# A change to a kernel

A Trainium2 kernel in raw Bass. Each change is traced through the code before it is run; then its result is given, and at the end why.

## The inputs

From the reference program:

~~~python
D_MODEL = 1024
BATCH = 1
SEQ = 256
DEPTH = 1
CHUNK = 64
Q_BLOCK = 128
SB_HEADS = 8
SB_HEAD_DIM = 64
SB_WIDTH = SB_HEADS * SB_HEAD_DIM
RW_HEADS = 8
RW_HEAD_DIM = 64
RW_WIDTH = RW_HEADS * RW_HEAD_DIM
W_LORA = 64
A_LORA = 64
G_LORA = 128
GN_EPS = RW_HEAD_DIM * 1e-5
N_BRANCH = 2
SB_COLS = 3 * SB_WIDTH
RW_COLS = 3 * RW_WIDTH + W_LORA + A_LORA + G_LORA
GATE_COLS = N_BRANCH * D_MODEL
IN_COLS = SB_COLS + RW_COLS + GATE_COLS
D_FF = ((8 * D_MODEL + 3 * 256 - 1) // (3 * 256)) * 256
RMS_EPS = 1e-6
D_MIX = D_MODEL
POOL_WIDTH = D_MIX // 4
POOL_WINDOWS = (2, 4, 8, 16)
N_POOL_GROUPS = len(POOL_WINDOWS)
POOL_GROUP_DIM = POOL_WIDTH // N_POOL_GROUPS
SSD_WIDTH = D_MIX - POOL_WIDTH
SSD_HEAD_DIM = 64
SSD_HEADS = SSD_WIDTH // SSD_HEAD_DIM
SSD_GROUPS = 4
SSD_HEADS_PER_GROUP = SSD_HEADS // SSD_GROUPS
SSD_STATE = 128
SSD_CONV = 4
SSD_CHUNK = 128
SSD_CONV_DIM = SSD_WIDTH + 2 * SSD_GROUPS * SSD_STATE
N_EXPERT_GROUPS = 4
EXPERTS_PER_GROUP = 8
TOP_K = 2
def setup_inputs(seed=0):
    out = dict(first_inputs(seed))
    for name, value in second_inputs(seed + 1).items():
        if name != "x":
            out[name + "_2"] = value
    return out
def setup_inputs(seed=0):
    import zlib
    import numpy as np
    out = dict(_drawn_inputs(seed))
    spreads = {}
    factors = {'lnx_b': 3.911, 'conv_b_2': 3.17, 'b_group_2': 8.0, 'b_router_2': 4.998, 'd_skip_2': 3.068}
    for name, (base, spread) in spreads.items():
        noise = np.random.default_rng([zlib.crc32(name.encode()), seed]).standard_normal(out[name].shape)
        drawn = base * np.exp(spread * noise) if base else spread * noise
        out[name] = __import__('jax').numpy.asarray(drawn.astype(out[name].dtype))
    for name, factor in factors.items():
        out[name] = (out[name] * factor).astype(out[name].dtype)
    return out
~~~

## The kernel

This version passes the check below. Parts that the changes do not touch are left out, as marked.

~~~python
import numpy as np
import concourse.bass as bass
from concourse import mybir
from contextlib import ExitStack
F32 = mybir.dt.float32
F32R = mybir.dt.float32r
U8 = mybir.dt.uint8
I32 = mybir.dt.int32
ALU = mybir.AluOpType
ACT = mybir.ActivationFunctionType
AX = mybir.AxisListType
P = 128
# ... lines 13 to 15 left out
KD = D // P
# ... lines 17 to 241 left out
        w, first, last = width[name]
# ... lines 243 to 252 left out
def build(nc, A, out):
    BANK = plan_banks()
    ctx = ExitStack()
    with ctx:
        sems = {}
        def S(name):
            if name not in sems:
                sems[name] = ctx.enter_context(nc.semaphore(name))
            return sems[name]
# ... lines 262 to 380 left out
        for c, last in enumerate((("qk", 1), ("qk", 3), ("v", 1))):
# ... lines 382 to 392 left out
        stream("sb_out", [(0, cols(A["w_sb_out"][0], 0, D))], ("sem", "sb_used", 1))
# ... lines 394 to 401 left out
        for c in range(n_down):
            stream(("down", c), [(0, cols(A["w_ffn_down"][0][DOWN_K[c] * P:DOWN_K[c + 1] * P, :], 0, D))],
                   ("dn", 1, 1) if c == n_down - 1 else ("sem", "down_used", c + 1))
# ... lines 405 to 414 left out
        for n, (key, parts, last) in enumerate(W):
# ... lines 416 to 433 left out
            parts = [p for q, p, _ in W if q == key][0]
            return SLOTS[key][0], sum(src.shape[1] * src.shape[2] for _, src in parts)
        def high_of(n):
            return (hi_rw if n < N_RW else hi)[n % 3]
        def parts_view(key, pattern, **dims):
            n = split_at[key]
            r, words = split_words(n)
            return [x.rearrange(pattern, **dims) for x in (high_of(n)[:, 0:words], ring_lo[:, r, 0:words])]
        def low_part(eng, n, c0, c1):
            r, _ = split_words(n)
            return eng.tensor_tensor(ring_lo[:, r, c0:c1], ring[:, r, c0:c1], high_of(n)[:, c0:c1].bitcast(F32), ALU.subtract)
        def consumed(eng, last):
            if last[0] == "sem":
                eng.wait_ge(S(last[1]), last[2])
            else:
                filled(eng, last)
        WHOLE_NORM = {0: 1, 1: 2, 2: 3, 6: 4}
        EP = EXPERTS // 2
        LEADING = 4
        w13_full = [S(f"w13_full{c}") for c in range(KD // 2)]
        w2_full = [[S(f"w2_full{q}{c}") for c in range(KE // 2)] for q in range(2)]
        base = ring[:, :, :].rearrange("p r w -> p (r w)")
        w13s = [[x.rearrange("p (k c) -> p k c", k=4) for x in two]
                for two in ([base[:, n * SLOT:(n + 1) * SLOT] for n in range(2)], [B(f"ew13_{n}") for n in range(2)])]
        w2s = [[[base[:, 2 * SLOT + c * SLOT // 2:2 * SLOT + (c + 1) * SLOT // 2] for c in range(2)], [B(f"ew2_{4 + c}") for c in range(2)]],
               [[B(f"ew2_{2 * x + c}") for c in range(2)] for x in range(2)]]
        w2s = [[[c.rearrange("p (k c) -> p k c", k=2) for c in x] for x in q] for q in w2s]
        w13_d = A["w13_2"][0].rearrange("e (p k) c -> p e k c", p=P)
        w2_d = A["w2_2"][0].rearrange("e (p k) c -> p e k c", p=P)
        x_tok = A["x"][0].rearrange("(i p) d -> p i d", p=P)
        out_tok = out[0].rearrange("(i p) d -> p i d", p=P)
        block = ctx.enter_context(nc.Block())
        @block.sync
        def _(sp):
            sp.dma_start(xres[:, :, :], x_tok).then_inc(S("x_in"), 16)
            def parameters(t):
                a = 0
                for name, r in PAR[t]:
                    src = A[name].rearrange("x y z -> (x y z)") if len(A[name].shape) == 3 else \
                        A[name].rearrange("x y -> (x y)")
                    sp.dma_start(parrow[a:a + r, t, :], src.rearrange("(r c) -> r c", c=P)).then_inc(S(f"par_in{t}"), 16)
                    a += r
            parameters(0)
            sp.dma_start(con[:, 0:P], A["consts"][:, 0:P]).then_inc(S("ident_in"), 16)
            freed_by = {}
            def bcast(dst, src, n):
                return sp.dma_start(dst, src.partition_broadcast(P)).then_inc(S(n), 16)
            for n, (key, parts, last) in enumerate(W):
                r = n % RING
                if n == 2:
                    sp.dma_start(con[:, P:NCONST], A["consts"][:, P:NCONST]).then_inc(S("con_in"), 16)
                    for t in range(1, NPAR):
                        parameters(t)
                if n == 3:
                    sp.dma_start(wua[0:64, :], A["w_up"][0]).then_inc(S("small_in"), 16)
                    sp.dma_start(wua[64:128, :], A["a_up"][0]).then_inc(S("small_in"), 16)
                    sp.dma_start(gup[:, :], A["g_up"][0]).then_inc(S("small_in"), 16)
                    sp.dma_start(B("lvlf"), A["levels"]).then_inc(S("lvl_in"), 16)
                if key == ("ada", 0):
                    bcast(g1, A["b_ada_2"][0, 2 * D:3 * D], "gate_in")
                    bcast(g2, A["b_ada_2"][0, 5 * D:6 * D], "gate_in")
                    sp.dma_start(b_perm, A["b_ada_2"][0, 3 * D:5 * D].rearrange("(s p k) -> p s k", s=2, k=KD)
                                 ).then_inc(S("gate_in"), 16)
                if key == ("ada", 3):
                    bcast(dtb, A["dt_bias_2"][0], "router_in")
                    sp.dma_start(wgr[:, :, 0:EG], A["w_group_2"][0].rearrange("(p k) c -> p k c", p=P)).then_inc(S("router_in"), 16)
                    sp.dma_start(wgr[:, :, EG:36], A["w_router_2"][0].rearrange("(p k) c -> p k c", p=P)).then_inc(S("router_in"), 16)
                    bcast(rbias[:, 0:EG], A["b_group_2"][0], "router_in")
                    bcast(rbias[:, EG:36], A["b_router_2"][0], "par2_in")
                    bcast(alog, A["a_log_2"][0], "par2_in")
                    bcast(dsk, A["d_skip_2"][0], "par2_in")
                if r in freed_by:
                    consumed(sp, freed_by[r])
                for c0, src in parts:
                    k, w = src.shape[1], src.shape[2]
                    dst = ring[:, r, c0:c0 + k * w].rearrange("p (k c) -> p k c", k=k)
                    sp.dma_start(dst, src).then_inc(slot_full[r], 16)
                freed_by[r] = last
            def load_w13(p, c, x):
                e = p * 2 + x
# ... lines 514 to 519 stand in the diff
                             w2_d[:, bass.ds(e, 1), 2 * c:2 * c + 2, :].rearrange("p e k c -> p (e k) c")
                             ).then_inc(w2_full[q][c], 16)
            sp.wait_ge(S("gms"), NT)
            drained(sp, ("pm",))
            for x in (1, 0):
                if x == 0:
                    for c in range(KE // 2):
                        for y in range(2):
# ... lines 528 to 534 stand in the diff
            def next_w13(p):
                for c in range(KD // 2):
# ... lines 537 to 551 stand in the diff
                    next_w13(it * 2 + (LEADING + 1 + q))
                    next_w2(it * 2 + (LEADING + q), q, it * 4 + 2 * (LEADING + q))
            for i in range(NT):
                for n in range(2):
                    if (i, n) != (1, 1):
                        sp.wait_ge(S("y_out"), 2 * i + n + 1)
                        sp.dma_start(out_tok[:, i, n * 512:(n + 1) * 512], xres[:, i, n * 512:(n + 1) * 512]).then_inc(S("stored"), 16)
            sp.wait_ge(S("stored"), 16 * 2 * NT)
        @block.tensor
        def _(pe):
            mm = nc.tensor.matmul
            ident = K("ident")
            def keep_busy(ps, n):
                for _ in range(n):
                    mm(ps[:, 0:512], ident, con[:, 0:512], start=True, stop=True)
            def norm_transposes(s):
                for kk in range(4):
                    ps = write(pe, ("hT", s, kk))
                    if kk == 0:
                        keep_busy(ps, (0, 7)[s])
                    for k2 in range(2):
                        for i in range(NT):
                            if kk == 0 and k2 == 0:
                                pe.wait_ge(S("xn"), 2 * s + i + 1)
                            k = 2 * kk + k2
                            last = nc.tensor.transpose(ps[:, (k2 * NT + i) * P:(k2 * NT + i + 1) * P],
                                                       xn[s][:, i, k * P:(k + 1) * P], ident)
                    last.then_inc(*full(("hT", s, kk)))
            def normed(s, k):
                if k % 2 == 0:
                    drained(pe, ("hT", s, k // 2))
            def feature_major(key, wkey, m0, m_in_slot, first=None):
                ps = write(pe, key)
                w = slot_view(wkey, KD)
                for j in range(2):
                    for k in range(KD):
                        if first is not None and j == 0:
                            normed(first, k)
                        c = (m_in_slot + j) * P
                        last = mm(ps[:, j * SEQ:(j + 1) * SEQ], w[:, k, c:c + P], hT[:, k, :],
                                  start=(k == 0), stop=(k == KD - 1))
                last.then_inc(*full(key))
            def token_major(key, wkey, i, lhs, nk=KD):
                ps = write(pe, key)
                w = slot_view(wkey, nk)
                for k in range(nk):
                    last = mm(ps[:, 0:512], lhs[k][:, i * P:(i + 1) * P], w[:, k, 0:512],
                              start=(k == 0), stop=(k == nk - 1))
                last.then_inc(*full(key))
            def halved(key):
                n = split_at[key]
                if n < BY_TWO:
                    pe.wait_ge(S("low"), n + 1)
                else:
                    pe.wait_ge(S("in2_low"), 2 * (n - BY_TWO) + 2)
            def by_parts(ps, a, b, start, stop):
                mm(ps, a[0], b[0], start=start, stop=False)
                mm(ps, a[0], b[1], start=False, stop=False)
                return mm(ps, a[1], b[0], start=False, stop=stop)
            def token_major_by_parts(key, wkey, i, high, low, ready):
                ps = write(pe, key)
                w = parts_view(wkey, "p (k c) -> p k c", k=KD)
                for k in range(KD):
                    ready(k)
                    last = by_parts(ps[:, 0:512], [x(k)[:, i * P:(i + 1) * P] for x in (high, low)], [x[:, k, :] for x in w],
                                    k == 0, k == KD - 1)
                last.then_inc(*full(key))
            def feature_major_by_parts(key, wkey, m_in_slot, x_hi, x_lo):
                ps = write(pe, key)
                w = parts_view(wkey, "p (k c) -> p k c", k=KD)
                for h in range(2):
                    c = (m_in_slot + h) * P
                    for k in range(KD):
                        last = by_parts(ps[:, h * SEQ:(h + 1) * SEQ], [x[:, k, c:c + P] for x in w], (x_hi[:, k, :], x_lo[:, k, :]),
                                        k == 0, k == KD - 1)
                last.then_inc(*full(key))
            pe.wait_ge(S("ident_in"), 16)
            def to_columns(t):
                rows = sum(r for _, r in PAR[t])
                pe.wait_ge(S(f"par_in{t}"), 16 * len(PAR[t]))
# ... lines 632 to 654 left out
            def spread(name, sem):
                pe.wait_ge(S(sem), 1)
# ... lines 657 to 1111 left out
            ada_chunk(8)
            for i in range(NT):
                pe.wait_ge(S("ys"), i + 1)
                for a in range(2):
                    transposes(("mt", i, a), [(c, ys[:, i, (4 * a + c) * P:(4 * a + c + 1) * P])
                                              for c in range(4 if a == 0 else 2)])
                if i == 0:
                    ada_sum(8)
                    drained(pe, ("pm",))
                else:
                    ada_chunk(9)
                for a in range(2):
                    drained(pe, ("mt", i, a))
                for n in range(2):
                    arrived(pe, ("out2", n))
                    token_major(("mx", i, n), ("out2", n), i, [mixT[:, k, :] for k in range(KD)])
                    if (i, n) == (1, 0):
                        ada_sum(9)
            def last_transposes(i):
                for c in range(4):
                    ps = write(pe, ("x5", i, c))
                    if c == 0:
                        pe.wait_ge(S("xn"), 6 + i + 1)
                    for k2 in range(2):
                        k = 2 * c + k2
                        last = nc.tensor.transpose(ps[:, k2 * P:(k2 + 1) * P], xn[3][:, i, k * P:(k + 1) * P], ident)
                    last.then_inc(*full(("x5", i, c)))
            last_transposes(0)
            pe.wait_ge(S("router_in"), 16 * 4)
            logits = write(pe, ("rt",))
            for i in range(NT):
                for k in range(KD):
                    if k % 2 == 0:
                        drained(pe, ("x5", i, k // 2))
                    last = mm(logits[:, i * 64:i * 64 + 36], hT[:, k, i * P:(i + 1) * P], wgr[:, k, :], start=(k == 0),
                              stop=(k == KD - 1))
                if i == 0:
                    keep_busy(write(pe, ("x5", 1, 0)), 2)
                    last_transposes(1)
            last.then_inc(*full(("rt",)))
            ps = write(pe, ("rk",))
            keep_busy(ps, 5)
            pe.wait_ge(S("chosen"), 1)
            sel = rtb[4][:, 0:NT * EXPERTS].rearrange("p (i c) -> p i c", i=NT)
            for n, terms in enumerate(((("strict", 0),), (("ones", 0), ("strict", 1)), (("ones", 0), ("ones", 1)))):
                for j, (name, i) in enumerate(terms):
                    last = mm(ps[:, n * EXPERTS:(n + 1) * EXPERTS], K(name), sel[:, i, :], start=(j == 0),
                              stop=(j == len(terms) - 1))
            last.then_inc(*full(("rk",)))
            spare_bank = (BANK["rk",][0] + 1) % 8
            pe.wait_ge(bank_free[spare_bank], max(t for bb, t in BANK.values() if bb == spare_bank) + 1)
            keep_busy(bank[spare_bank], 2)
            for b in range(8):
                uses = max(t for bb, t in BANK.values() if bb == b) + 1
                pe.wait_ge(bank_free[b], uses)
            def clear_sums():
                pe.wait_ge(S("zero"), 1)
                for b in range(4):
                    mm(bank[b][:, 0:512], rs[0:1, 0:1].to_broadcast([1, P]), gtmp[0:1, 0:512], start=True, stop=False,
                       skip_group_check=True)
            def residual_sums():
                pe.wait_ge(S("x_new"), 6)
                for i in range(NT):
                    for n in range(2):
                        mm(bank[2 * i + n][:, 0:512], ident, xres[:, i, n * 512:(n + 1) * 512], start=True, stop=False,
                           skip_group_check=True)
            def gather(half, b0):
                for k in range(4 * half, 4 * half + 4):
                    b = bank[b0 + (k % 4) // 2]
                    for i in range(NT):
                        for x in (x_hi, x_lo):
                            last = mm(b[:, (k % 2) * SEQ:(k % 2 + 1) * SEQ], x[:, i, k * P:(k + 1) * P], one[:, i, :],
                                      start=(i == 0 and x is x_hi), stop=(i == NT - 1 and x is x_lo))
                    if k % 2:
                        last.then_inc(S("gathered"), 1)
            def both(b, x):
                return bank[b][x * CAP:(x + 1) * CAP, 0:512]
            def hidden(p, q, quads):
                pe.wait_ge(S("hg"), quads * 4)
                if not isinstance(p, int) or p > 0:
# ... lines 1192 to 1203 stand in the diff
                for f in range(KE):
                    last = nc.tensor.transpose(bank[6][:, f * P:(f + 1) * P], ac[:, 0, f * P:(f + 1) * P], ident)
                last.then_inc(S("turns"), 1)
            def turn_weights(q, quads):
                pe.wait_ge(S("onew"), quads)
                for i in range(NT):
                    last = nc.tensor.transpose(bank[7][:, i * P:(i + 1) * P], onew[:, i, q, :], ident)
                last.then_inc(S("w_turns"), 1)
            def expert_out(p, q, turn):
                pe.wait_ge(S("ac_turned"), p + 1)
                for c in range(KE // 2):
                    pe.wait_ge(w2_full[q][c], turn * 32 + 32)
                    for n in range(2):
                        for f in (2 * c, 2 * c + 1):
                            for x in range(2):
                                last = mm(both(4 + n, x), acT[:, 0, f, x * CAP:(x + 1) * CAP],
                                          w2s[q][x][f // 2][:, f % 2, n * 512:(n + 1) * 512], start=(f == 0), stop=(f == KE - 1))
                        if c == KE // 2 - 1 and n == 0:
                            last.then_inc(S("y_first"), 1)
                    last.then_inc(S("w2_used"), 1)
            def combine(p):
                pe.wait_ge(S("y_low"), p * 2 + 2)
                pe.wait_ge(S("w_turned"), p + 1)
                for i in range(NT):
                    for n in range(2):
                        for y in (y_hi[n], y_lo[:, n, :]):
                            last = mm(bank[2 * i + n][:, 0:512], oneT[:, i * P:(i + 1) * P], y, start=False, stop=False,
                                      skip_group_check=True)
                    if isinstance(p, int) and p == EP - 1:
                        last.then_inc(S("summed"), 1)
            pe.wait_ge(S("x_split"), NT)
            pe.wait_ge(S("one"), 1)
            gather(0, 4)
            gather(1, 6)
            pe.wait_ge(S("crowded"), 1)
            many = pe.value_load(crowded[0:1, 0:1])
            with pe.If(many < 1):
                hidden(0, 0, 1)
                residual_sums()
                turn_ac(0)
                turn_weights(0, 1)
                expert_out(0, 0, 0)
                with pe.Fori(0, EP // 2 - 1) as it:
                    p = it * 2 + 1
                    hidden(p, 1, it + 1)
                    pe.wait_ge(S("one"), it + 2)
                    pe.wait_ge(S("y_slots"), p * 2)
                    gather(0, 4)
                    turn_ac(p)
                    combine(p - 1)
                    pe.wait_ge(S("hg"), it * 4 + 6)
                    gather(1, 4)
                    turn_weights(1, it + 1)
                    pe.wait_ge(S("hg"), it * 4 + 8)
                    expert_out(p, 1, it)
                    p = it * 2 + 2
                    hidden(p, 0, it + 2)
                    combine(p - 1)
                    turn_ac(p)
                    turn_weights(0, it + 2)
                    expert_out(p, 0, it + 1)
                hidden(EP - 1, 1, EP // 2)
                combine(EP - 2)
                turn_ac(EP - 1)
                turn_weights(1, EP // 2)
                expert_out(EP - 1, 1, EP // 2 - 1)
                keep_busy(bank[6], 3)
                combine(EP - 1)
            with pe.Else():
                clear_sums()
                with pe.Fori(0, EP // 2) as two:
# ... lines 1275 to 1281 stand in the diff
                                    for k in range(KD):
                                        last = mm(bank[4 + 2 * i + half][:, 0:512], hT[:, k, i * P:(i + 1) * P],
                                                  w13s[x][k // 4][:, k % 4, half * EF:(half + 1) * EF], start=(k == 0), stop=(k == KD - 1))
                                    last.then_inc(S("hidden"), 1)
                            for i in range(NT):
                                pe.wait_ge(S("act_out"), it * 4 + (2 * x + i + 1))
                                for f in range(KE):
                                    last = nc.tensor.transpose(bank[4 + 2 * i][:, f * P:(f + 1) * P],
                                                               ac[:, i, f * P:(f + 1) * P], ident)
                                last.then_inc(S("turns"), 1)
                            for c in range(KE // 2):
                                pe.wait_ge(w2_full[q][c], two * 32 + 32)
                            for i in range(NT):
                                pe.wait_ge(S("turned"), it * 4 + (2 * x + i + 1))
                                for n in range(2):
                                    for f in range(KE):
# ... lines 1298 to 1303 stand in the diff
        def _(act):
            A_ = nc.scalar.activation
            def bcast(dst, src, n):
                return act.dma_start(dst, src.partition_broadcast(P)).then_inc(S(n), 16)
            squares = [0]
            def next_square():
                if squares[0]:
                    act.wait_ge(S("sq"), squares[0])
                squares[0] += 1
            def pre_norm(n, ready, dump):
                for i in range(NT):
                    ready(i)
                    next_square()
                    A_(dump, xres[:, i, :], ACT.Square, accum_out=ss[n][:, i:i + 1]).then_inc(S("sq"), 1)
            def root(n):
                act.wait_ge(S("ms"), WHOLE_NORM[n])
                A_(sd[n][:, 0:NT], ms[n][:, 0:NT], ACT.Sqrt).then_inc(S("sd"), 1)
            def load_root(n):
                act.wait_ge(S("sd"), 1)
                A_(spare[:, n:n + 1], sd[0][:, 0:1], ACT.Sqrt)
            def transposed(s, scale, bias):
                for kk in (0, 2):
                    ps = filled(act, ("hT", s, kk))
                    for k2 in range(2):
                        k = 2 * kk + k2
                        kw = {"bias": bias(k)} if bias else {}
                        ins = A_(hT[:, k, :], ps[:, k2 * SEQ:(k2 + 1) * SEQ], ACT.Identity, scale=scale(k), **kw)
                    ins.then_inc(*free(("hT", s, kk)))
            def post_norm(n, name):
                for j in range(4):
                    half, i = (j // 2, j % 2) if name == "mo" else (j % 2, j // 2)
                    ps = filled(act, (name, i, half))
                    next_square()
                    A_(junk[:, 0:512], ps[:, :], ACT.Square, accum_out=ss[n][:, 2 * i + half:2 * i + half + 1]
                       ).then_inc(S("sq"), 1)
                root(n)
            def high_half(n, a):
                if a == 0:
                    arrived(act, SPLIT[n][0])
                    if n >= 3:
                        consumed(act, SPLIT[n - 3][1])
                r, words = split_words(n)
                f = slice(a * words // 2, (a + 1) * words // 2)
                A_(high_of(n)[:, f], ring[:, r, f], ACT.Copy).then_inc(S("high"), 1)
            def high_parts(n):
                for a in range(2):
                    high_half(n, a)
            def transposed_high(s, scale, bias):
                for kk in range(4):
                    ps = filled(act, ("hT", s, kk))
                    for k2 in range(2):
                        k = 2 * kk + k2
                        kw = {"bias": bias(k)} if bias else {}
                        ins = A_(hT_hi[s][:, k, :], ps[:, k2 * SEQ:(k2 + 1) * SEQ], ACT.Identity, scale=scale(k), **kw)
                    ins.then_inc(S("h_high"), 1)
            pre_norm(0, lambda i: act.wait_ge(S("x_in"), 16), junk)
            root(0)
            drained(act, ("par", 0))
            transposed(0, lambda k: par("norm_mix_pre", k), None)
            for kk in range(4):
                drained(act, ("hT", 0, kk))
            A_(hT_hi[0][:, :, :], hT[:, :, :], ACT.Copy).then_inc(S("h0_high"), 1)
            high_parts(0)
            act.wait_ge(S("omu"), 1)
            def shifted(m):
                if m < 4:
                    return rT[:, m, :]
                if m < 8:
                    return kT[:, m - 4, :]
                return vT[:, m - 8, :] if m < 12 else lora[:, m - 12, :]
            for j in RW_ORDER:
                ps = filled(act, ("rw", j))
                for h in range(2):
                    ins = A_(shifted(2 * j + h), ps[:, h * SEQ:(h + 1) * SEQ], ACT.Identity, scale=omu[:, 2 * j + h:2 * j + h + 1])
                ins.then_inc(S("rw_own"), 1)
                if j == 6:
                    high_parts(1)
                    for t in range(1, NPAR):
                        drained(act, ("par", t))
                    drained(act, ("rw", 6))
                    A_(lora[0:64, 0, :], lora[0:64, 0, :], ACT.Tanh).then_inc(S("lora"), 1)
                    A_(lora[:, 1, :], lora[:, 1, :], ACT.Sigmoid).then_inc(S("lora"), 1)
# ... lines 1386 to 1663 left out
            with act.If(many < 1):
# ... lines 1665 to 1671 left out
                def silu(p):
                    act.wait_ge(S("w13_used"), p * 4 + 4)
# ... lines 1674 to 1688 left out
                with act.Fori(0, EP // 2 - 1) as it:
# ... lines 1690 to 1697 left out
            with act.Else():
                with act.Fori(0, EP) as it:
# ... lines 1700 to 1749 left out
        def _(dve):
# ... lines 1751 to 2299 left out
            def of_quad(buf, t):
                return buf[:, bass.ds(t * 8, 8)].unsqueeze(2).to_broadcast([P, 4 * NT, CAP])
# ... lines 2302 to 2331 left out
            with dve.If(many < 1):
# ... lines 2333 to 2336 left out
                def weigh(t):
                    dve.wait_ge(S("one"), t + 1)
                    if not isinstance(t, int) or t > 0:
# ... lines 2340 to 2376 left out
                with dve.Fori(0, EP // 2 - 2) as it:
# ... lines 2378 to 2393 left out
            with dve.Else():
                with dve.Fori(0, EP) as it:
                    for x in range(2):
                        for i in range(NT):
                            dve.wait_ge(S("sa"), it * 4 + (2 * x + i + 1))
                            V.scalar_tensor_tensor(by_row(ac[:, i, :]), in_rows(sa[:, i, :]), gate[:, i, bass.ds(it * 2 + x, 1)],
# ... lines 2400 to 2445 left out
~~~

## The check

Each version is built for the chip and then run in the instruction-level simulator with its race detector on. The run must end, and the outputs must be finite and agree with the reference within bounds. A version can fail by a data race, a semaphore race, a deadlock, NaN or inf, wrong values, a read of memory that it has not written, or a refusal by the build. The simulator fills memory that was never written with NaN and refuses most reads of bytes that still belong to an earlier tile.

## Change 1, to the kernel above

~~~diff
--- before.py
+++ after.py
@@ -514,6 +514,10 @@
                 sp.dma_start(w13s[x][c // 2][:, 2 * (c % 2):2 * (c % 2) + 2, :],
                              w13_d[:, bass.ds(e, 1), 2 * c:2 * c + 2, :].rearrange("p e k c -> p (e k) c")
                              ).then_inc(w13_full[c], 16)
+            def load_row(p, k, x):
+                e = p * 2 + x
+                sp.dma_start(w13s[x][0][:, k:k + 1, :],
+                             w13_d[:, bass.ds(e, 1), k:k + 1, :].rearrange("p e k c -> p (e k) c")).then_inc(w13_full[0], 16)
             def load_w2(p, q, c, x):
                 e = p * 2 + x
                 sp.dma_start(w2s[q][x][c],
@@ -528,7 +532,9 @@
                             load_w2(1, 1, c, y)
                     for r in range(RING):
                         filled(sp, freed_by[r])
-                for c in range(KD // 2):
+                for k in range(2):
+                    load_row(0, k, x)
+                for c in range(1, KD // 2):
                     load_w13(0, c, x)
                 for c in range(KE // 2):
                     load_w2(0, 0, c, x)
@@ -537,15 +543,28 @@
                     sp.wait_ge(S("w13_used"), p * 4 + (c + 1))
                     for x in range(2):
                         load_w13(p + 1, c, x)
+            def second_w13():
+                for k in range(2):
+                    sp.wait_ge(*((S("first_row"), 1) if k == 0 else (S("w13_used"), 1)))
+                    for x in range(2):
+                        load_row(1, k, x)
+                for c in range(1, KD // 2):
+                    sp.wait_ge(S("w13_used"), c + 1)
+                    for x in range(2):
+                        load_w13(1, c, x)
             def next_w2(p, q, used):
                 for c in range(KE // 2):
                     sp.wait_ge(S("w2_used"), used + (c + 1))
                     for x in range(2):
                         load_w2(p + 2, q, c, x)
-            with sp.Fori(0, LEADING // 2) as it:
+            second_w13()
+            next_w2(0, 0, 0)
+            next_w13(1)
+            next_w2(1, 1, 2)
+            with sp.Fori(0, LEADING // 2 - 1) as it:
                 for q in range(2):
-                    next_w13(it * 2 + q)
-                    next_w2(it * 2 + q, q, it * 4 + 2 * q)
+                    next_w13(it * 2 + (2 + q))
+                    next_w2(it * 2 + (2 + q), q, it * 4 + (4 + 2 * q))
             next_w13(LEADING)
             with sp.Fori(0, EP // 2 - 1 - LEADING // 2) as it:
                 for q in range(2):
@@ -1192,12 +1211,14 @@
                     pe.wait_ge(S("ac_turned"), p)
                     pe.wait_ge(S("w_turned"), p)
                 for c in range(KD // 2):
-                    pe.wait_ge(w13_full[c], p * 32 + 32)
+                    pe.wait_ge(w13_full[c], p * 32 + (64 if c == 0 else 32))
                     for k in (2 * c, 2 * c + 1):
                         for half in range(2):
                             for x in range(2):
                                 last = mm(both(6 + half, x), hg[:, k, (2 * q + x) * CAP:(2 * q + x + 1) * CAP],
                                           w13s[x][k // 4][:, k % 4, half * EF:(half + 1) * EF], start=(k == 0), stop=(k == KD - 1))
+                        if isinstance(p, int) and p == 0 and k == 0:
+                            last.then_inc(S("first_row"), 1)
                     last.then_inc(S("w13_used"), 1)
             def turn_ac(p):
                 pe.wait_ge(S("ac"), p + 1)
@@ -1275,7 +1296,7 @@
                     for q in range(2):
                         it = two * 2 + q
                         for c in range(KD // 2):
-                            pe.wait_ge(w13_full[c], it * 32 + 32)
+                            pe.wait_ge(w13_full[c], it * 32 + (64 if c == 0 else 32))
                         for x in range(2):
                             for i in range(NT):
                                 for half in range(2):
@@ -1298,6 +1319,8 @@
                                         last = mm(bank[2 * i + n][:, 0:512], acT[:, i, f, :],
                                                   w2s[q][x][f // 2][:, f % 2, n * 512:(n + 1) * 512],
                                                   start=False, stop=False, skip_group_check=True)
+                                    if x == 1 and i == 0 and n == 0:
+                                        last.then_inc(S("first_row"), 1)
                                 if x == 1:
                                     last.then_inc(*((S("w13_used"), 4) if i == 0 else (S("w2_used"), 2)))
         @block.scalar
~~~

### Trace

1. Hunks in diff order.
 - `load_row(p, k, x)`: new helper; DMA of one k row of expert `p*2+x` into `w13s[x][0][:, k:k+1, :]`, +16 on `w13_full[0]`.
 - First loads: chunk 0 of pair 0 becomes `load_row(0, 0, x)` and `load_row(0, 1, x)`; chunks 1 to 3 keep `load_w13`.
 - `second_w13()`: pair 1, chunk 0 by rows, gated by the new semaphore `first_row` and then by `w13_used`.
 - Trips for p = 0 and 1 are peeled; the Fori shrinks from 2 trips to 1 with shifted indices.
 - `hidden`: the wait on `w13_full[0]` becomes `p * 32 + 64`; pair 0 increments `first_row`.
 - Else branch on PE: the same wait change on `it`, and an increment of `first_row` on the x=1, i=0, n=0 matmul.

2. Shapes of `load_row`. KD = 1024/128 = 8, so there are four chunks of two k rows. `w13s[x][0]` has `k=4` rows. `load_w13` with c=0 writes rows `2 * (c % 2)` = 0 to 2 of `w13s[x][0]`, from source rows 0 to 2. `load_row` with k=0 and k=1 writes those same two rows from the same source rows. Row k=1 goes where PE reads it, `w13s[x][k // 4][:, k % 4, ...]` = `[0][:, 1]`. The access patterns are a slice and a rearrange of the same form, with partitions in dim 0. No new memory is allocated.

3. Do the first loads still wait for the old tenants of these bytes? For x=1 they follow `drained(sp, ("pm",))`. For x=0 they follow `for r in range(RING): filled(sp, freed_by[r])`. The row loads stand in the same place as the chunk-0 load they replace, behind both.

4. Peeled trips. LEADING = 4. The old Fori ran 2 trips with q = 0, 1, so p = 0, 1, 2, 3 with `used` = 0, 2, 4, 6. The new order is `second_w13()` for 0, `next_w2(0, 0, 0)`, `next_w13(1)`, `next_w2(1, 1, 2)`, then one trip: `next_w13(2)`, `next_w2(2, 0, 4)`, `next_w13(3)`, `next_w2(3, 1, 6)`. `next_w13(LEADING)` follows. The sequence and thresholds agree.

5. Can `first_row` free row 0 too soon? In `hidden`, `if isinstance(p, int) and p == 0 and k == 0` runs after both halves and both x of k=0, so `last` is the final of four matmuls that read row 0. The TensorE page of the Trainium skill says matmuls start and complete in program order, so one increment on the last of them covers all four. `hidden(0, 0, 1)` passes a Python 0, so the increment is emitted; `last` is rebound for k=1, so `w13_used` sits on another matmul. Row 1 waits `w13_used >= 1`, after k=1. The WAR side holds.

6. Else branch. All `hT` matmuls of both x precede the output matmuls of x=1, so an increment at x=1, i=0, n=0 comes after every w13 read of that pair. It is raised again in later pairs, but SP waits only for 1 and nothing clears it. The later `last.then_inc(*((S("w13_used"), 4) ...` attaches to the n=1 matmul. No hang arises here: SP gets `first_row` in either branch.

7. Now the count on `w13_full[0]`. Does each wait equal the total that has been requested by then?
 - Pair 0: x in (1, 0), k in (0, 1): 4 DMAs, 4 × 16 = 64. The wait for p=0 is 0 + 64 = 64, the whole sum. No pair-1 load can be issued before it passes, since `first_row` comes after it. Good.
 - Pair 1: `second_w13` again issues 4 row DMAs, 64 more, so the total is 128. The wait for p=1 is 32 + 64 = 96.
 - Pair 2: `load_w13(2, 0, x)` twice, total 160. The wait for p=2 is 64 + 64 = 128.
 - A middle pair, p=7: total 128 + 6 × 32 = 320; wait 7 × 32 + 64 = 288.
 - Last pair, p=15 (EP = 32/2 = 16): total 128 + 14 × 32 = 576; wait 15 × 32 + 64 = 544.
 From p=1 on, every wait is short by 32, which is two DMAs.

8. What does 96 prove at p=1? Four increments of 16 can raise the semaphore from 64 to 128, and the wait asks for half. Row 0's DMAs are issued after `first_row`; row 1's only after `w13_used >= 1`. SP does not wait for row 0 to land between them, so all four may be in flight together. The DMA page of the Trainium skill says DMAs on one queue are not ordered in completion and that in-flight DMAs sharing a semaphore can fill each other's count. Thus 96 can be reached by the two row-0 loads, by the two row-1 loads, or by a mixture of partial engine counts.

9. Does another line on PE cover the missing 32? The next waits in `hidden` are on `w13_full[1]` to `w13_full[3]`, and they stand behind the matmuls with k=0 and k=1. `hg`, `ac_turned` and `w_turned` come from the compute engines and concern other buffers. So the matmuls with k=0 and k=1 for pair 1 read `w13s[x][0]` rows that a DMA may still be writing. This is also an unordered read after write on SBUF.

10. Later pairs. At p=2 the wait of 128 may pass on pair 1's total, before either load of pair 2's chunk 0 has landed; stale weights of pair 1 are then possible. On the write side, `load_w13(2, 0, x)` is issued after `w13_used >= 5`, which no longer implies that pair 1's rows have landed, so two writes to those bytes are unordered as well. The Else branch has the same shortfall through `it * 32 + 64`, so both branches are affected.

11. Values on a usual schedule: at p=1 PE has run `residual_sums`, `turn_ac`, `expert_out` and more since the loads were issued, so the rows have probably landed and the numbers may come out right. The lack of ordering exists on every schedule all the same, so a detector should object whatever the timing.

12. Ranking. Shapes, peeling, `first_row` and the WAR side hold. The fault is that `p * 32 + (64 if c == 0 else 32)` omits the second extra 32 brought by `second_w13`. It is met first at the pair-1 wait for 96, which different subsets of four concurrent DMA increments can satisfy, and which the remaining increments are not ordered with. The data race on `w13s[x][0]` follows from it at the next matmuls, after the wait itself. The forecast is a semaphore race, with a data race on the same bytes as the close second; wrong values rank below both.

Verdict before the run: it fails with a semaphore race (chance of passing: 4 in 100).

### Result

The version failed with a semaphore race.

~~~text
SemaphoreRace: PE (I-4991) waits for semaphore $119 w13_full0 >= 96, which can be met by SP (I-252) (incremented it to 80), SP (I-253) (incremented it to 96) and also by SP (I-255) (incremented it to 112), SP (I-256) (incremented it to 128): on hardware the wait may pass after either.
~~~

## Trying a fix

Steps 7 and 12 found it: the message's `w13_full0 >= 96` is pair 1's wait, which either two of the four row loads (80, 96, 112, 128) can satisfy. A dedicated semaphore for row 1 leaves 32 per pair on `w13_full[0]`, also in the Else loop's runtime count.

~~~diff
--- before.py
+++ after.py
@@ -518,5 +518,6 @@
                 e = p * 2 + x
                 sp.dma_start(w13s[x][0][:, k:k + 1, :],
-                             w13_d[:, bass.ds(e, 1), k:k + 1, :].rearrange("p e k c -> p (e k) c")).then_inc(w13_full[0], 16)
+                             w13_d[:, bass.ds(e, 1), k:k + 1, :].rearrange("p e k c -> p (e k) c")
+                             ).then_inc(w13_full[0] if k == 0 else S("w13_row1_full"), 16)
             def load_w2(p, q, c, x):
                 e = p * 2 + x
@@ -1212,5 +1213,7 @@
                     pe.wait_ge(S("w_turned"), p)
                 for c in range(KD // 2):
-                    pe.wait_ge(w13_full[c], p * 32 + (64 if c == 0 else 32))
+                    pe.wait_ge(w13_full[c], p * 32 + 32)
+                    if c == 0:
+                        pe.wait_ge(S("w13_row1_full"), q * 32 + 32)
                     for k in (2 * c, 2 * c + 1):
                         for half in range(2):
@@ -1297,5 +1300,7 @@
                         it = two * 2 + q
                         for c in range(KD // 2):
-                            pe.wait_ge(w13_full[c], it * 32 + (64 if c == 0 else 32))
+                            pe.wait_ge(w13_full[c], it * 32 + 32)
+                            if c == 0:
+                                pe.wait_ge(S("w13_row1_full"), q * 32 + 32)
                         for x in range(2):
                             for i in range(NT):
~~~

Pairs 0 and 1 each add 32 to both semaphores, and later pairs add 32 to `w13_full[0]` alone, so `p * 32 + 32` is always the full sum. The row-1 waits ask 32 and 64; repeated later they are already met, and pair 1's increments are ordered after pair 0's. One more semaphore is taken, a small risk. A second hidden fault is possible, though `first_row` traces clean in both branches. Chance of passing: 90 in 100.

The patched version passed the check.

The run confirms that the patched version passes; it was not run on a chip. The patch cures the fault: each chunk-0 wait now asks for all its loads. It keeps the row loads, the peeling and `first_row`, and gives up one more semaphore. Both waits carrying the slip are mended, in `hidden` and in the Else loop, but a run takes only one arm of `pe.If(many < 1)`, so the hunk in the other arm is not proven.

## Why change 1 failed

The Trainium skill's DMA page gives the rule: in-flight DMAs that share a semaphore can fill each other's count, with stale data observed on trn2. Before the change, each wait asked for the whole sum, and the next pair's loads were issued only after `w13_used`, hence after that wait. With the change, pair 1's wait asks for 96 of a total of 128, and every later wait is short by the same 32, so on the chip PE could multiply by weights that have not landed.

The trace in hindsight. The forecast was right, and by the real cause. Step 7's count decided it, and step 8 named the sets of increments that the message lists. Recounted, the totals and waits of step 7 hold for pairs 0, 1, 2, 7 and 15. Step 10's stale weights at p = 2 and its unordered writes follow from the same shortfall; the patched version has neither, since its totals on `w13_full[0]` are 64 after pair 1 and 96 after pair 2, exactly what is awaited. The result does not settle step 11, whose guess about landing times rests on no run. Step 9's word on `hg` and `ac_turned` leans partly on left-out lines.

To carry over. When one load is split into several that share a counting semaphore, recount the total after each later round against every wait, including rounds where the split is repeated. Loads in flight together may share a semaphore when the wait asks for the sum of them all; a wait for only some of them needs a semaphore of its own.
